# A change to a kernel

A Trainium2 kernel in Tile. Each change is traced through the code before it is run; then its result is given, and at the end why.

## The inputs

From the reference program:

~~~python
D_MODEL = 1024
BATCH = 1
SEQ = 512
DEPTH = 1
D_RNN = 1344
RNN_BLOCKS = 16
RNN_BLOCK_W = D_RNN // RNN_BLOCKS
RNN_CONV_W = 4
LRU_C = 8.0
N_HEADS = 16
N_KV = 4
HEAD_DIM = 64
GROUP = N_HEADS // N_KV
CMP_LEN = 32
CMP_STRIDE = 16
CMP_HIDDEN = 128
SEL_LEN = 64
N_SELECT = 16
WINDOW = 512
Q_BLOCK = 64
D_FF = 3 * D_MODEL
FFN_CONV_W = 3
EPS = 1e-6
NEG = -1e30
FORCE = 1e6
kernel_name = 'hybrid_rglru_nsa_convffn'
_drawn_inputs = setup_inputs
def setup_inputs(seed: int = 0) -> dict:
    key = jax.random.key(seed)
    k = jax.random.split(key, 28)
    def nrm(kk, shape, scale):
        return jax.random.normal(kk, shape, jnp.float32) * scale
    d, hd = D_MODEL, HEAD_DIM
    n_in = 2 * D_RNN + N_HEADS * hd + 6 * N_KV * hd + 3 * N_HEADS + 2 * d
    u = jax.random.uniform(k[9], (D_RNN,), jnp.float32, 0.9, 0.999)
    sg = u ** (1.0 / LRU_C)
    lam = jnp.log(sg) - jnp.log1p(-sg)
    return {
        'x': nrm(k[0], (BATCH, SEQ, d), 1.0),
        'norm1_g': 1.0 + nrm(k[1], (d,), 0.02),
        'w_in': nrm(k[2], (d, n_in), d ** -0.5),
        'rnn_conv_w': nrm(k[3], (RNN_CONV_W, D_RNN), RNN_CONV_W ** -0.5),
        'rnn_conv_b': nrm(k[4], (D_RNN,), 0.02),
        'rg_w_a': nrm(k[5], (RNN_BLOCKS, RNN_BLOCK_W, RNN_BLOCK_W), RNN_BLOCK_W ** -0.5),
        'rg_b_a': nrm(k[6], (D_RNN,), 0.02),
        'rg_w_x': nrm(k[7], (RNN_BLOCKS, RNN_BLOCK_W, RNN_BLOCK_W), RNN_BLOCK_W ** -0.5),
        'rg_b_x': nrm(k[8], (D_RNN,), 0.02),
        'lru_lambda': lam,
        'w_rnn_out': nrm(k[10], (D_RNN, d), D_RNN ** -0.5),
        'q_norm_g': 1.0 + nrm(k[11], (hd,), 0.02),
        'k_cmp_norm_g': 1.0 + nrm(k[12], (hd,), 0.02),
        'k_slc_norm_g': 1.0 + nrm(k[13], (hd,), 0.02),
        'k_win_norm_g': 1.0 + nrm(k[14], (hd,), 0.02),
        'cmp_pe_k': nrm(k[15], (CMP_LEN, hd), 0.1),
        'cmp_w1_k': nrm(k[16], (CMP_LEN * hd, CMP_HIDDEN), (CMP_LEN * hd) ** -0.5),
        'cmp_w2_k': nrm(k[17], (CMP_HIDDEN, hd), CMP_HIDDEN ** -0.5),
        'cmp_pe_v': nrm(k[18], (CMP_LEN, hd), 0.1),
        'cmp_w1_v': nrm(k[19], (CMP_LEN * hd, CMP_HIDDEN), (CMP_LEN * hd) ** -0.5),
        'cmp_w2_v': nrm(k[20], (CMP_HIDDEN, hd), CMP_HIDDEN ** -0.5),
        'w_attn_out': nrm(k[21], (N_HEADS * hd, d), (N_HEADS * hd) ** -0.5),
        'w_out': nrm(k[22], (d, d), d ** -0.5),
        'norm2_g': 1.0 + nrm(k[23], (d,), 0.02),
        'w_up': nrm(k[24], (d, 2 * D_FF), d ** -0.5),
        'ffn_conv_w': nrm(k[25], (FFN_CONV_W, 2 * D_FF), FFN_CONV_W ** -0.5),
        'ffn_conv_b': nrm(k[26], (2 * D_FF,), 0.02),
        'w_down': nrm(k[27], (D_FF, d), D_FF ** -0.5),
    }
def setup_inputs(seed=0):
    import zlib
    import numpy as np
    out = dict(_drawn_inputs(seed))
    spreads = {}
    factors = {'norm1_g': 6.662,
     'rg_b_a': 24.75,
     'rg_b_x': 8.0,
     'q_norm_g': 8.0,
     'k_cmp_norm_g': 50.155,
     'k_slc_norm_g': 8.0,
     'k_win_norm_g': 8.0,
     'cmp_pe_k': 8.0,
     'cmp_pe_v': 27.536,
     'norm2_g': 15.532,
     'ffn_conv_b': 15.375,
     'rnn_conv_b': 3.635}
    for name, (base, spread) in spreads.items():
        noise = np.random.default_rng([zlib.crc32(name.encode()), seed]).standard_normal(out[name].shape)
        drawn = base * np.exp(spread * noise) if base else spread * noise
        out[name] = jnp.asarray(drawn.astype(out[name].dtype))
    for name, factor in factors.items():
        out[name] = (out[name] * factor).astype(out[name].dtype)
    return out
~~~

## The kernel

This version passes the check below. Parts that the changes do not touch are left out, as marked.

~~~python
from contextlib import ExitStack, nullcontext
import numpy as np
import concourse.bass as bass
import concourse.tile as tile
from concourse import mybir
F32 = mybir.dt.float32
F32R = mybir.dt.float32r
I32 = mybir.dt.int32
AF = mybir.ActivationFunctionType
ALU = mybir.AluOpType
AX = mybir.AxisListType
PSUM = bass.MemoryType.PSUM
S = 512
D = 1024
D_RNN = 1344
D_FF = 3072
CH = 126
NCH = 11
NEG = -8e30
EPS = 1e-6
KO = D // 128
FC = D_FF // 128
# ... lines 23 to 35 left out
LAG = 2
STEPS = (1, 1, 2, 2, 0, 0)
CMP_AT, CSTEP = 3, 4
MS_L0, MS_L, KL1, KL2, QN_L = 4, 3, 12, 14, 6
MS1, RT1, SQ_W = 3, 9, 4
VP0 = 4
HPRI = 200
# ... lines 43 to 48 stand in the diff
RNN_STEPS = ("rx0 rx1 rx2 rx3 rg0 rx4 rx5 rg1 scan0 rgate0 rgate1 rg2 rgate2 rgate3 rx6 gelu0 rx7 rgate4 rgate5 rg3 "
             "scan1 rx8 rx9 rgate6 rx10 rgate7 gelu1 rgate8 rg4 rg5 scan2 rgate9 gelu2")
RNN_STEPS = [(s.rstrip("0123456789"), int(s.lstrip("abcdefghijklmnopqrstuvwxyz"))) for s in RNN_STEPS.split()]
MERGE = ("roa0 roa1 roa2 rob0 a0 a1 roa3 b0 b1 roa4 rob1 a2 b2 roa5 a3 b3 roa6 rob2 a4 b4 a5 b5 roa7 rob3 "
         "a6 b6 a7 b7").split()
def weight_plan():
    p = [("kc", 0, 1024), ("kc", 1, 1024), ("vc", 0, 1024), ("vc", 1, 1024)]
    p += [("ks", 0, 1024), ("kw", 0, 1024), ("w1k", 0, 1024), ("w1k", 1, 1024), ("q", 0, 1024)]
    p += [("w1v", 0, 1024), ("w1v", 1, 1024), ("q", 1, 1024), ("w2", 0, 192)]
    p += [("v0", 0, 912), ("v0", 1, 912), ("v0", 2, 608)]
    for k, c in FILLS:
        if k == "k":
            p += [("ks", c, 1024), ("kw", c, 1024)]
        elif k == "v":
            p += [("v1", 0, 1024), ("v1", 1, 1024)]
        elif k in ("q", "mga", "mgr"):
            p.append((k, c, 1024))
    p += [("ao", c, 1024) for c in range(8)]
    p += [(k, c, 256 if (k, c) == ("rg", 5) else 1024) for k, c in RNN_STEPS if k not in ("scan", "gelu")]
    for step in MERGE:
        p += [(step[:3], int(step[3:]), 1024)] if step[:2] == "ro" else []
    p += [("wo", c, 1024) for c in range(8)]
    for j in range(NPL):
        p += [("up", j, 1024), ("up", FC + j, 1024)]
# ... lines 73 to 79 stand in the diff
def drain(g):
    while True:
        try:
            next(g)
        except StopIteration as e:
            return e.value
def rows(c):
    return min(CH, D_RNN - CH * c)
class Kern:
    def __init__(self, tc, nc, a, out):
        self.tc, self.nc, self.a, self.out = tc, nc, a, out
        self.wpos = 0
        self.wpri = 0
        self.pool_lo = False
        self.wready = {}
        self.sum_steps = self.sums()
        self.sum_at = SUM_AT
        self.sum_done = NPL - 1
        self.rp2 = None
    def wtiles(self, rp=None, one=True):
        one = one and rp is not None
        raw = (rp or self.wp).tile([128, 1024], F32, name="wraw", bufs=1 if one else 2)
        hi = self.wp.tile([128, 1024], F32R, name="whi", bufs=3)
        lo = self.wp.tile([128, 1024], F32R, name="wlo", bufs=3)
        return raw, hi, lo
    def _wprep(self, i, rp=None, pri=None):
        nc = self.nc
        name, c, n = PLAN[i]
        more = self.rp2 if rp is None and i % 2 else None
# ... lines 109 to 114 stand in the diff
        if name in ("u1", "u2", "u3"):
            while self.sum_done < c:
                next(self.sum_steps)
            s = lambda n: self.ws[c][32 * n:32 * n + 32].rearrange("r (p x) -> (r p) x", p=4)
# ... lines 119 to 129 stand in the diff
        with self.tc.high_priority(self.wpri if pri is None else pri):
            self.last_hi = nc.scalar.copy(hi[:, :n], raw[:, :n])
            if self.pool_lo and (name, c) not in DVE_LO:
                for o in range(0, n, 256):
                    e = slice(o, min(o + 256, n))
                    nc.gpsimd.tensor_sub(lo[:, e], raw[:, e], hi[:, e].bitcast(F32))
            else:
                e = 512 if name == "rob" else n
                nc.vector.tensor_sub(lo[:, :e], raw[:, :e], hi[:, :e].bitcast(F32))
        if name == "rob":
            r = rows(NCH - 1)
            b = lambda x: x[:r, 512:].rearrange("p (m b c) -> p m b c", m=2, b=2)[:, :, 1]
            with self.tc.high_priority(HPRI):
                nc.vector.tensor_sub(b(hi), b(raw), b(hi).bitcast(F32))
        if name == "rg" and n == 1024:
            x = hi[:, 512:]
            with self.tc.high_priority(HPRI):
                nc.scalar.activation(x, x.bitcast(F32), AF.Copy, scale=self.cc[:, C_HL:C_HL + 1])
                nc.vector.scalar_tensor_tensor(x, lo[:, 512:].bitcast(F32), self.cc[:, C_HL + 1:C_HL + 2],
                                               x.bitcast(F32), ALU.mult, ALU.add)
        self.wready[(name, c)] = (hi, lo)
    def w(self, name, c, ahead=1):
        i = WIDX[(name, c)]
        while self.wpos <= min(i + ahead, len(PLAN) - 1):
            self._wprep(self.wpos)
            self.wpos += 1
        return self.wready.pop((name, c))
    def mm3(self, ps, wt, cols, rhs, first, last, rows=128):
        nc = self.nc
        wh, wl = (w[:rows, cols] for w in wt)
        xh, xl = (x[:rows] for x in rhs)
        nc.tensor.matmul(ps, wh, xh, start=first, stop=False)
        nc.tensor.matmul(ps, wh, xl, start=False, stop=False)
        nc.tensor.matmul(ps, wl, xh, start=False, stop=last)
    def proj_g(self, name, c):
        wt = self.w(name, c)
        ps = self.mmps()
        for k in range(KO):
            self.mm3(ps, wt, slice(128 * k, 128 * k + 128), (self.xh[:, k], self.xl[:, k]), k == 0, k == KO - 1)
            yield
        return ps
    def mmps(self):
        if self.early is None:
            return self.ps.tile([128, S], F32, name="mm", bufs=self.mmb)
        tag = EARLY[self.early]
        self.early += 1
        return self.ps.tile([128, S], F32, name="em", tag={"m": "mm", "S": "S"}[tag], bufs={"m": 2, "S": 3}[tag])
    def proj(self, name, c):
        return drain(self.proj_g(name, c))
    def split(self, hi, lo, src):
        self.nc.scalar.copy(hi, src)
        self.nc.vector.tensor_sub(lo, src, hi.bitcast(F32))
    def rsqrt(self, y, m, t):
        v = self.nc.vector
        v.tensor_scalar(y.bitcast(I32), m.bitcast(I32), -0.5, 1597463007.0, op0=ALU.mult, op1=ALU.add)
        v.tensor_mul(t, y, y)
        v.tensor_mul(t, t, m)
        v.scalar_tensor_tensor(t, t, -10.0 / 3, t, ALU.add, ALU.mult)
        v.scalar_tensor_tensor(y, t, 5.0, y, ALU.add, ALU.mult)
        v.tensor_mul(t, y, y)
        v.scalar_tensor_tensor(t, t, -0.5 * (3.0 / 8) ** 3, m, ALU.mult, ALU.mult)
        v.scalar_tensor_tensor(y, t, 1.5 * 3.0 / 8, y, ALU.add, ALU.mult)
    def norm_in(self, k, x, gcol):
# ... lines 193 to 195 left out
        return nc.vector.scalar_tensor_tensor(self.xl[:, k], x, g, self.xh[:, k].bitcast(F32), ALU.mult, ALU.subtract)
    def norm_sq(self, k, x, pool):
# ... lines 198 to 201 left out
        else:
            sq = pool.tile([128, S], F32, name="sq", bufs=2)
            nc.scalar.activation(sq, x, AF.Square)
            nc.gpsimd.tensor_tensor(self.sqa, self.sqa, sq, ALU.add)
    def build(self):
        tc, nc, a = self.tc, self.nc, self.a
        tp = lambda name, **kw: tc.tile_pool(name=name, bufs=1, reuse_waits="tile", **kw)
        L = ExitStack()
        with L:
            L.enter_context(tp("rpad", side="right")).tile([128, 56], F32, name="rpad")
            self.cst = L.enter_context(tp("cst"))
            self.wp = L.enter_context(tp("wp"))
            xp = self.xp = L.enter_context(tp("xp"))
            drp = self.drp = L.enter_context(tc.tile_pool(name="drp", bufs=1, space=bass.MemoryType.DRAM))
            self.mg = {}
            for n in ("mga", "mgr"):
                for c in range(8):
                    self.mg[n, c] = drp.tile([128, S], F32, name=f"{n}{c}")
# ... lines 220 to 228 left out
            R2 = ExitStack()
            with R2:
                with tp("at") as self.at, ExitStack() as at_ps, tc.manual_schedule(engines={mybir.EngineType.PE}):
                    self.ps = at_ps.enter_context(tp("psA", space=PSUM))
                    self.mmb = 2
                    self.early = 0
                    with tp("ea1", side="right") as self.ea:
                        pss = self.norm1()
                    with tp("ea2", side="right") as self.ea:
                        self.before_heads(pss)
                    self.early = None
                    otp = R2.enter_context(tp("otp", side="right"))
                    self.ot = otp.tile([128, KO, S], F32, name="ot")
                    self.mgo = at_ps.enter_context(tp("mgo"))
                    self.pool_lo = True
                    with tp("hd") as self.hd:
                        fills = self.heads()
                    otl = R2.enter_context(tp("otl", side="right"))
                    self.out_split(otl)
                    for _ in fills:
                        self.tick()
                    self.pool_lo = False
                mgp = L.enter_context(tp("mgp"))
                self.ma = mgp.tile([128, KO, S], F32, name="ma")
                PB = ExitStack()
                self.ps = PB.enter_context(tp("psB", space=PSUM))
                self.mmb = 7
                with tp("xr") as self.xr:
                    self.attn_out()
            with tp("hgp", side="right") as self.hgp:
                self.hgh, self.hgl = {}, {}
                self.wpri = HPRI
                with tp("rnn") as self.rn:
                    self.rnn()
                self.wpri = 0
                with tp("mrg") as self.mr:
# ... lines 265 to 267 left out
                    self.xn = mgp.tile([128, KO, S], F32, name="xn", tag="ma")
                    self.w_out()
            with tp("ff") as self.ff, tc.manual_schedule(engines={mybir.EngineType.PE}):
                self.ffn()
            PB.close()
    def run(self, g):
        while True:
# ... lines 275 to 279 left out
    def norm1(self):
        nc, a, at = self.nc, self.a, self.ea
# ... lines 282 to 290 left out
        c = [slice(n * j, n * j + n) for j in range(4)]
# ... lines 292 to 295 left out
        for _ in range(10):
            nc.tensor.matmul(msp, warm[:, 0:128], warm, start=True, stop=True)
        nc.vector.memset(self.ones.bitcast(F32), 1.0)
        pss = [self.mmps() for _ in range(2)]
        for j in range(4):
            for i in range(2):
                k = 2 * j + i
                raw, hi, lo = wt[i]
                self.split(hi[:, c[j]], lo[:, c[j]], raw[:, c[j]])
                xl = self.norm_in(k, x[:, k], P_G1)
                if i == 1:
                    for kk in (k - 1, k):
                        o = slice(128 * kk, 128 * kk + 128)
# ... lines 309 to 329 left out
        def token_rstd():
            ms = msp[:, 0:8].rearrange("p (t c) -> p t c", t=4)
# ... lines 332 to 353 left out
        nc, at = self.nc, self.at
# ... lines 355 to 361 left out
        self.pool_lo = True
# ... lines 363 to 371 left out
        for _ in range(VP0):
# ... lines 373 to 388 left out
        return self.ps.tile(shape, F32, name="sp", tag=tag, bufs=n)
    def heads(self):
# ... lines 391 to 400 left out
        for _ in range(6):
            next(S0, None)
            fill(1)
        cs = self.cmp_scores(0)
        drain(cs)
# ... lines 406 to 413 left out
        for h in range(16):
            nx = self.scores(h + 1) if h < 15 else iter(())
            at = self.attend(h, cur, mid)
            for step, ns in enumerate(STEPS):
# ... lines 418 to 420 left out
                if step == CMP_AT and h % 4 == 3 and h < 15:
                    cs = self.cmp_scores(h // 4 + 1)
# ... lines 423 to 426 left out
            if h < 15:
                cur = drain(nx)
# ... lines 429 to 453 left out
    def compress_in(self, kind, pss):
        nc, at = self.nc, self.ea
# ... lines 456 to 467 left out
        flat = lambda t: t.rearrange("p g m q -> p (g m q)")
# ... lines 469 to 478 left out
        nc, at = self.nc, self.ea
        ch = getattr(self, "ch" + kind)
        ps = self.mmps()[:, 0:272].rearrange("p (s g i) -> p s g i", s=2, g=4)
# ... lines 482 to 510 left out
    def compress_out(self):
        nc, at, keep = self.nc, self.ea, self.at
        w2h, w2l = self.w("w2", 0)
        hk, (hv, hvl) = self.hk, self.hv
        ps = self.mmps()[:, 0:256].rearrange("p (g d) -> p g d", g=4)
# ... lines 516 to 524 left out
        ps = self.mmps()[:, 0:128]
        self.mm3(ps, (w2h, w2l), slice(0, 128), (hk[:, 0], hk[:, 1]), True, True)
        kc = at.tile([128, 128], F32, name="kcn")
        k2 = at.tile([128, 128], F32, name="kc2")
# ... lines 529 to 533 left out
        def rest():
            ms = self.ps.tile([128, 128], F32, name="T", bufs=2)
# ... lines 536 to 542 left out
    def head_ms(self, ps, dst):
        nc, at = self.nc, self.at
# ... lines 545 to 547 left out
        def rest():
            ms = self.short_ps([128, 4, 2])
# ... lines 550 to 555 left out
        nc, at = self.nc, self.at
# ... lines 557 to 563 left out
    def k_pair(self, p):
        nc, at = self.nc, self.at
        raws = []
        msb = at.tile([128, 4, 4], F32, name="kms", bufs=2)
        for x, name in enumerate(("ks", "kw")):
            ps = yield from self.proj_g(name, p)
            raw = at.tile([128, S], F32, name="kraw", bufs=2)
# ... lines 571 to 592 left out
    def k_fin(self, g, x):
        nc, at = self.nc, self.at
# ... lines 595 to 597 left out
        raw = self.kraw[g // 2][x]
# ... lines 599 to 606 left out
        nc, at = self.nc, self.at
        ps = yield from self.proj_g("q", c)
# ... lines 609 to 623 left out
        nc, at = self.nc, self.at
# ... lines 625 to 656 left out
        nc, at = self.nc, self.at
# ... lines 658 to 660 left out
            ps = self.ps.tile([128, n], F32, name="mm", bufs=self.mmb)
# ... lines 662 to 671 left out
    def cmp_scores(self, g):
        nc, at = self.nc, self.at
        s = self.hd.tile([128, 4, 4, 32], F32, name="cs", bufs=1)
        lo = self.hd.tile([128, 4, 4, 32], F32, name="cl", bufs=1)
        for r2 in range(2):
            ps = self.ps.tile([128, 2, 4, 64], F32, name="S", bufs=3)
# ... lines 678 to 688 left out
        s3 = s.rearrange("p r t i -> p (r t) i")
        m = self.hd.tile([128, 16], F32, name="cmx", bufs=2)
        nc.vector.tensor_reduce(m, s3, axis=AX.X, op=ALU.max)
# ... lines 692 to 698 left out
        nc.vector.tensor_reduce(sm, s3, axis=AX.X, op=ALU.add)
# ... lines 700 to 707 left out
    def cmp_probs(self, g):
        nc, at = self.nc, self.at
        p = self.cp
        T = self.ps.tile([128, S], F32, name="T", bufs=2)
# ... lines 712 to 725 left out
        nc, at = self.nc, self.at
# ... lines 727 to 739 left out
            ps = self.ps.tile([128, len(xs), n], F32, name="S", bufs=3)
# ... lines 741 to 759 left out
    def attend(self, h, s, mid):
        nc, at = self.nc, self.at
# ... lines 762 to 765 left out
        first = [True]
        def pv(lhsT, rhs, q0, last=False):
# ... lines 768 to 771 left out
        for bank in ([(0, 0)], [(0, 1), (0, 3)], [(1, 1), (1, 3)], [(1, 0)], [(0, 2), (1, 2)]):
            T = self.ps.tile([128, S], F32, name="T", bufs=2)
# ... lines 774 to 816 left out
    def attn_out(self):
# ... lines 818 to 823 left out
        for m in range(8):
            wt = self.w("ao", m)
            ps = self.ps.tile([128, S], F32, name="mm", bufs=self.mmb)
# ... lines 827 to 831 left out
            ins = nc.vector.tensor_mul(self.ma[:, m], ps, self.ma[:, m]).ins
# ... lines 833 to 870 left out
    def rnn(self):
# ... lines 872 to 876 left out
        def rx(c):
# ... lines 878 to 889 left out
            self.split(xch, xcl, xc)
            if (c ^ 1) < NCH:
                st[c ^ 1] = rn.tile([128, S], F32R, name="st", bufs=4)
                i = slice(0, 42) if c % 2 else slice(84, 126)
# ... lines 894 to 896 left out
        def gates(t, xs):
# ... lines 898 to 901 left out
            for o in range(n)[::-1]:
                for gi in range(2):
                    pss[o, gi] = self.ps.tile([128, S], F32, name="mm", bufs=self.mmb)
                    b = gi * n + o
                    self.mm3(pss[o, gi], wt, slice(128 * b, 128 * b + 128), xs[o][1:], True, n == 1, rows(2 * t + o))
            for o in range(n)[::-1]:
# ... lines 908 to 918 left out
                res.append((c, r, iv))
            return res
        def scan(batch):
            av = {}
            for c, r, iv in batch:
# ... lines 924 to 928 left out
                nc.vector.scalar_tensor_tensor(r, tm, 1.0, r, ALU.add, ALU.mult)
            for c, r, iv in batch:
                self.tab(r, r, AF.Sqrt, scale=-1.0)
                nc.vector.tensor_mul(iv, iv, r)
                nc.vector.tensor_tensor_scan(iv, av[c], iv, 0.0, ALU.mult, ALU.add)
                hc[c] = iv
        def rgate(c):
            ps = self.proj("rgate", c)
            gs[c] = self.hgp.tile([128, S], F32, name="g", tag=f"l{c}")
            if c < 8:
                self.last_g = nc.scalar.copy(gs[c], ps)
            else:
                with self.tc.high_priority(HPRI):
# ... lines 942 to 944 left out
        def gelu(cs):
            for c in cs:
# ... lines 947 to 952 left out
                self.split(self.hgh[c][:n], self.hgl[c][:n], hg[:n])
                if c == NCH - 1:
                    self.hgb = self.hgp.tile([128, S], F32R, name="hgb")
                    nc.scalar.copy(self.hgb[:n], hg[:n])
# ... lines 957 to 959 left out
        for step in RNN_STEPS:
# ... lines 961 to 963 left out
            elif kind == "rg":
                hs[n] = gates(n, [xs[c] for c in range(2 * n, min(2 * n + 2, NCH))])
            elif kind == "scan":
                scan(sum((hs[t] for t in range(2 * n, 2 * n + 2)), []))
            elif kind == "rgate":
# ... lines 969 to 971 left out
    def merge(self):
        nc, mr = self.nc, self.mr
        sg, ps = {}, {}
        def part(m, w, cs):
            for i, c in enumerate(cs):
                self.mm3(ps[m], w, slice(128 * i, 128 * i + 128), (self.hgh[c], self.hgl[c]), c == 0, False, CH)
        def early(m):
# ... lines 979 to 982 left out
            ps[m] = self.ps.tile([128, S], F32, name="mm", bufs=self.mmb)
            part(m, w, range(8))
        for step in MERGE:
# ... lines 986 to 988 left out
            elif kind == "rob":
                wh, wl = self.w("rob", m)
            elif kind == "a":
# ... lines 992 to 995 left out
            else:
# ... lines 997 to 1001 left out
                self.split(self.mh[:, m], self.ml[:, m], sg[m])
    def w_out(self):
        nc, mr = self.nc, self.mr
        for m in range(8):
            wt = self.w("wo", m)
            ps = self.ps.tile([128, S], F32, name="mm", bufs=self.mmb)
            for k in range(KO):
                self.mm3(ps, wt, slice(128 * k, 128 * k + 128), (self.mh[:, k], self.ml[:, k]), k == 0, k == KO - 1)
            xr = mr.tile([128, S], F32, name="xr", bufs=2)
            nc.sync.dma_start(xr, self.a["x"][:, m])
            nc.vector.tensor_add(self.xn[:, m], ps, xr)
        for m in range(8):
            self.norm_in(m, self.xn[:, m], P_G2)
        for m in range(8):
            self.norm_sq(m, self.xn[:, m], mr)
        self.wpri = HPRI
        man = self.tc.manual_schedule(engines={mybir.EngineType.PE})
        man.__enter__()
        ps = [self.proj("up", 0)]
        ms = self.ps.tile([128, S], F32, name="misc")[:, 0:8].rearrange("p (t c) -> p t c", t=4)
        for t in range(4):
            nc.tensor.matmul(ms[:, t], self.sqa[:, 128 * t:128 * t + 128], self.cc[:, C_ONE:C_ONE + 2],
# ... lines 1024 to 1027 left out
        with self.tc.high_priority(HPRI):
            nc.vector.tensor_scalar(m, ms[:, :, 0], 1.0 / D, EPS, op0=ALU.mult, op1=ALU.add)
            self.rsqrt(y, m, w)
            nc.scalar.copy(e, y.rearrange("p (t o) -> p t o", o=1).to_broadcast([128, 4, 128]))
        ps.append(self.proj("up", FC))
        with self.tc.high_priority(HPRI):
            pt = self.ps.tile([128, S], F32, name="mm", bufs=self.mmb)
            for t in range(4):
                nc.tensor.transpose(pt[:, 128 * t:128 * t + 128], e[:, t], self.ident)
            nc.scalar.copy(self.rstd, pt)
        man.__exit__(None, None, None)
        self.up0 = ps
    def sums(self):
        nc, a = self.nc, self.a
        self.ws = {}
        def first(j, h):
            if h == 0:
                self.ws[j] = self.drp.tile([128, 2048], F32, name=f"ws{j}")
            o = slice(64 * h, 64 * h + 64)
            nc.sync.dma_start(self.ws[j][o], a["wi"][j, o])
        def add(j, o, src):
            nc.gpsimd.dma_start(self.ws[j][o], src, accum_op=ALU.add, max_dma_last_dim=8192)
        js = list(range(NPL, FC))
        for n in range(len(js) + 3):
            for h in range(2):
                if n < len(js):
                    first(js[n], h)
                    yield
            if 0 <= n - 1 < len(js):
                add(js[n - 1], slice(0, 64), a["wa"][js[n - 1]])
            if 0 <= n - 2 < len(js):
                add(js[n - 2], slice(96, 128), self.ws[js[n - 2]][32:64])
            if 0 <= n - 3 < len(js):
# ... lines 1061 to 1066 stand in the diff
        nu = 2 * FC
        f = [ff.tile([128, 8, S], F32, name="f0")]
        fs = lambda j: f[j // 8][:, j % 8]
        npw = self.npw
        def conv(src, c, neg=False):
            tap = lambda j: npw[:, j * FC + c - FC:j * FC + c - FC + 1] if neg else pc(P_FW, j * nu + c)
            y = ff.tile([128, S], F32, name="y", bufs=4)
            nc.scalar.activation(y, src, AF.Identity, bias=pc(P_FB, c), scale=tap(2))
            for j in (1, 0):
                n = 2 - j
                nc.vector.scalar_tensor_tensor(y[:, n:], src[:, 0:S - n], tap(j), y[:, n:], ALU.mult, ALU.add)
            return y
        def plain(c):
            ps = self.up0.pop(0) if self.up0 else self.proj("up", c)
            nc.vector.tensor_mul(ps, ps, self.rstd)
            return conv(ps, c)
# ... lines 1083 to 1091 stand in the diff
                nc.vector.scalar_tensor_tensor(x[:, k], self.xn[:, k], pc(P_G2, k), self.rstd, ALU.mult, ALU.mult)
                if k % 4 == 3:
                    yield
            lo, hi = slice(0, 256), slice(256, 512)
            b11, b12, b21, b22 = x[:, 0:4, lo], x[:, 0:4, hi], x[:, 4:8, lo], x[:, 4:8, hi]
            t = lambda: tmp.tile([128, 4, 256], F32, name="t", bufs=3)
            op("b11", b11)
            t1 = t()
            nc.vector.tensor_sub(t1, b11, b12)
# ... lines 1101 to 1103 left out
            nc.vector.scalar_tensor_tensor(t2, t1, -1.0, b22, ALU.mult, ALU.subtract)
# ... lines 1105 to 1107 left out
            nc.vector.tensor_sub(t3, b22, b12)
            yield
            op("t3", t3)
            op("b22", b22)
# ... lines 1112 to 1114 left out
            nc.vector.scalar_tensor_tensor(t4, t2, -1.0, b21, ALU.mult, ALU.subtract)
# ... lines 1116 to 1118 left out
        def prod(ps, w, o, name, start=False):
            for k in range(4):
                c = slice(o + 128 * k, o + 128 * k + 128)
                xh, xl = (x[:, k] for x in SB[name])
                nc.tensor.matmul(ps, w[0][:, c], xh, start=start and k == 0, stop=False, skip_group_check=True)
                nc.tensor.matmul(ps, w[0][:, c], xl, start=False, stop=False, skip_group_check=True)
                nc.tensor.matmul(ps, w[1][:, c], xh, start=False, stop=(k == 3), skip_group_check=True)
        def seed(j):
            r0 = self.ps.tile([128, S], F32, name="mm", bufs=self.mmb)
            r1 = self.ps.tile([128, S], F32, name="mm", bufs=self.mmb)
            a, d, c, e = r0[:, 0:256], r0[:, 256:512], r1[:, 0:256], r1[:, 256:512]
            w = self.w("u1", j, WLEAD)
            prod(a, w, 0, "b11", True)
            prod(c, w, 512, "t2", True)
            w = self.w("u2", j, WLEAD)
# ... lines 1134 to 1141 stand in the diff
                nc.vector.tensor_tensor(c, e, ac, ALU.add)
                self.last_sum = nc.vector.tensor_tensor(e, c, ad[:, 256:512], ALU.add)
            return r0, r1
        def rest(j, r0, r1):
            w = self.w("u3", j, WLEAD)
            prod(r0[:, 256:512], w, 0, "b22")
            prod(r0[:, 0:256], w, 512, "b21")
            w = self.w("u4", j, WLEAD)
            prod(r1[:, 0:256], w, 0, "t4")
# ... lines 1151 to 1157 stand in the diff
                yg = plain(j)
                nc.scalar.activation(yg, yg, AF.Gelu_apprx_tanh)
                next(steps, None)
                gated(j, yg, plain(FC + j))
                next(steps, None)
# ... lines 1163 to 1213 stand in the diff
    sizes = [D_RNN, D_RNN, 1024] + [256] * 6 + [48, 1024, 1024]
    names = ["rx", "rgate", "q", "kc", "vc", "ks", "vs", "kw", "vw", "ng", "mgr", "mga"]
    wi, o = {}, 0
    for n, s in zip(names, sizes):
        wi[n] = w_in[:, o:o + s]
        o += s
    def kmaj(w):
        return w.reshape(-1, 128, w.shape[1]).transpose(1, 0, 2)
    chans = [slice(CH * c, min(CH * c + CH, D_RNN)) for c in range(NCH)]
# ... lines 1223 to 1234 left out
    def up(c):
        return kmaj(np.asarray(i["w_up"])[:, 128 * c:128 * c + 128])
    W = np.zeros((len(PLAN), 128, 1024), f)
    for t, (n, c, cols) in enumerate(PLAN):
        if n in ("rx", "rgate"):
            w = wi[n][:, chans[c]]
            if n == "rx":
                more = wi["rgate"][:, 1260:1304] if c == NCH - 1 else wi["rgate"][:, 1304 + 2 * c:1306 + 2 * c]
            else:
                more = wi["rgate"][:, 1324 + 2 * c:1326 + 2 * c]
            b = kmaj(np.concatenate([w, more], 1))
        elif n in ("q", "kc", "vc", "ks", "kw", "mgr", "mga"):
            b = kmaj(wi[n][:, 128 * c:128 * c + 128])
        elif n == "v0":
            v = np.concatenate([wi["vs"][:, :128], wi["vw"][:, :128], wi["ng"]], 1)
            b = kmaj(v)[:, 3 * c:3 * c + 3]
        elif n == "v1":
            v = np.concatenate([wi["vs"][:, 128:], wi["vw"][:, 128:]], 1)
            b = kmaj(v)[:, 4 * c:4 * c + 4]
        elif n in ("w1k", "w1v"):
            b = kmaj(np.asarray(i["cmp_w1_" + n[2]]))[:, 8 * c:8 * c + 8]
        elif n == "w2":
            w2k, w2v = np.asarray(i["cmp_w2_k"]), np.asarray(i["cmp_w2_v"])
            b = np.concatenate([w2k, w2k, w2v], 1)
        elif n == "ao":
            b = kmaj(np.asarray(i["w_attn_out"])[:, 128 * c:128 * c + 128])
        elif n == "rg":
            cs = range(2 * c, min(2 * c + 2, NCH))
            b = [gate_block(np.asarray(i[w]), co, co) for w in ("rg_w_a", "rg_w_x") for co in cs]
            if len(cs) == 2:
                for w in ("rg_w_a", "rg_w_x"):
                    for co in cs:
                        z = gate_block(np.asarray(i[w]), co, co ^ 1)
                        k = slice(84, 126) if co % 2 else slice(0, 42)
                        b.append(np.concatenate([z[k], z[k], z[k], np.zeros((2, 128), f)]))
            b = np.stack(b, 1)
        elif n == "roa":
            b = ro[:, :8, 128 * c:128 * c + 128]
        elif n == "rob":
            b = [ro[:, k, 128 * m:128 * m + 128] for m in (2 * c, 2 * c + 1) for k in (8, 9)]
            for m in (2 * c, 2 * c + 1):
                r = ro[:84, 10, 128 * m:128 * m + 128]
                z = np.zeros((2, 128), f)
                b += [np.concatenate([r, r[h:h + 42], z]) for h in (0, 42)]
            b = np.stack(b, 1)
        elif n == "wo":
            b = kmaj(np.asarray(i["w_out"])[:, 128 * c:128 * c + 128])
        elif n == "up":
            b = up(c)
        elif n == "u1":
            b = np.concatenate([up(c)[:, 0:4], np.zeros((128, 4, 128), f)], 1)
        elif n == "u2":
            continue
        elif n == "u3":
            b = np.concatenate([np.zeros((128, 4, 128), f), up(c)[:, 4:8]], 1)
# ... lines 1290 to 1296 stand in the diff
    for j in range(NPL, FC):
        g, v = up(j), up(FC + j)
        w0[j] = np.stack([g[:, 0:4], v[:, 0:4], g[:, 4:8], g[:, 0:4]])
        wa[j] = np.stack([v[:, 0:4], v[:, 4:8]])
    pp = np.zeros((128, NP_), f)
    pp[:, P_G1:P_G1 + 8] = np.asarray(i["norm1_g"]).reshape(8, 128).T
    pp[:, P_G2:P_G2 + 8] = np.asarray(i["norm2_g"]).reshape(8, 128).T
    for col, n in ((P_KS, "k_slc_norm_g"), (P_KW, "k_win_norm_g"), (P_KC, "k_cmp_norm_g"), (P_QG, "q_norm_g")):
        pp[:, col] = np.tile(np.asarray(i[n]), 2)
# ... lines 1306 to 1313 left out
    nu = 2 * FC
    for j in range(3):
        pp[:, P_FW + j * nu:P_FW + (j + 1) * nu] = np.asarray(i["ffn_conv_w"])[j].reshape(nu, 128).T
    pp[:, P_FB:P_FB + nu] = np.asarray(i["ffn_conv_b"]).reshape(nu, 128).T
# ... lines 1318 to 1332 left out
    def pe_pad(pe):
        p = np.asarray(pe).reshape(2, 8, 2, 64).transpose(2, 3, 1, 0).reshape(128, 1, 8, 2)
# ... lines 1335 to 1337 left out
    x = np.asarray(i["x"])[0].T.reshape(8, 128, S).transpose(1, 0, 2)
    arrays = {"w": W, "pp": pp, "cc": cc, "pek": pe_pad(i["cmp_pe_k"]), "pev": pe_pad(i["cmp_pe_v"]),
              "x": x, "wi": w0.reshape(FC, 128, 2048), "wa": wa.reshape(FC, 64, 2048)}
    return {k: np.ascontiguousarray(v) for k, v in arrays.items()}
def kernel(**inputs):
# ... lines 1343 to 1352 left out
    y = np.asarray(r.results[0]["out_0"])
    return np.ascontiguousarray(y.transpose(1, 0, 2).reshape(D, S).T)[None]
~~~

## The check

Each version is built for the chip and then run in the instruction-level simulator with its race detector on. The run must end, and the outputs must be finite and agree with the reference within bounds. A version can fail by a data race, a semaphore race, a deadlock, NaN or inf, wrong values, a read of memory that it has not written, or a refusal by the build. The simulator fills memory that was never written with NaN and refuses most reads of bytes that still belong to an earlier tile. Tile gives a tile its slot at its first write; tiles of one tag take their slots in the order in which the code first writes them, while other ready work may be reordered; a deadlock over slots is found when the kernel is built.

## Change 1, to the kernel above

~~~diff
--- before.py
+++ after.py
@@ -43,6 +43,9 @@
 DVE_LO = (("q", 0), ("w1v", 0))
 NPL = 6
 DLAST = 2
+def pair(n):
+    k = 8 * (n // 4) + n % 4
+    return k, k + 4
 SUM_AT, SUM_RATE = 20, ((43, 1.0), (66, 2.4), (82, 16.0), (116, 2.0), (999, 3.0))
 WLEAD = 2
 EARLY = "mmSSSmmSSmmm"
@@ -73,7 +76,10 @@
     p += [("u1", NPL, 1024), ("u2", NPL, 1024)]
     for j in range(NPL, FC):
         p += [("u1", j + 1, 1024), ("u2", j + 1, 1024)] * (j + 1 < FC) + [("u3", j, 1024), ("u4", j, 512)]
-    p += [("dn", c, 1024) for c in range(24)]
+    for n in range(FC // 2):
+        p += [("d1", n, 1024), ("d2", n, 1024)]
+    for n in range(FC // 2):
+        p += [("d3", n, 1024), ("d4", n, 512)]
     return p
 PLAN = weight_plan()
 WIDX = {(n, c): i for i, (n, c, _) in enumerate(PLAN)}
@@ -96,12 +102,19 @@
         self.sum_at = SUM_AT
         self.sum_done = NPL - 1
         self.rp2 = None
+        self.dpad = None
     def wtiles(self, rp=None, one=True):
         one = one and rp is not None
         raw = (rp or self.wp).tile([128, 1024], F32, name="wraw", bufs=1 if one else 2)
         hi = self.wp.tile([128, 1024], F32R, name="whi", bufs=3)
         lo = self.wp.tile([128, 1024], F32R, name="wlo", bufs=3)
         return raw, hi, lo
+    def dtiles(self, i):
+        own = (i - WIDX[("d1", 0)]) % 4 == 3
+        if own and not self.dpad:
+            self.dpad = self.dd.tile([128, 56], F32, name="dpad")
+        p, b = (self.dd, 1) if own else (self.wp, 3)
+        return [p.tile([128, 1024], F32R, name=t, bufs=b) for t in ("whi", "wlo")]
     def _wprep(self, i, rp=None, pri=None):
         nc = self.nc
         name, c, n = PLAN[i]
@@ -109,6 +122,14 @@
         if name == "w2":
             raw = self.ea.tile([128, n], F32, name="w2r")
             hi, lo = (self.wp.tile([128, 1024], F32R, name=t, bufs=3) for t in ("whi", "wlo"))
+        elif name in ("d1", "d2"):
+            if name == "d1" and 0 < c < FC // 2 - 1:
+                self.down_sums(c + 1)
+            raw = self.dn_raw.pop((name, c))
+            hi, lo = self.dtiles(i)
+        elif name in ("d3", "d4"):
+            raw = (more or self.wp).tile([128, 1024], F32, name="wraw", bufs=2)
+            hi, lo = self.dtiles(i)
         else:
             raw, hi, lo = self.wtiles(rp or more, more is None)
         w = self.a["w"][i, :, :n]
@@ -119,17 +140,25 @@
             q = {"u1": ((0, 512, w[:, 0:512]), (512, 1024, s(3))),
                  "u2": ((0, 512, s(0)), (512, 1024, s(1))),
                  "u3": ((0, 512, s(2)), (512, 1024, w[:, 512:1024]))}[name]
+        elif name in ("d1", "d2"):
+            q = ()
+        elif name == "d3":
+            s3 = self.dd.tile([128, 512], F32, name="s3", bufs=2)
+            nc.sync.dma_start(s3, self.ds[c])
+            q = ((512, 1024, w[:, 512:1024]),)
         else:
             q = ((0, n, w),)
         for o, e, src in q:
             dma = nc.sync.dma_start(raw[:, o:e], src)
-        while self.sum_at <= i:
+        if name == "d3":
+            nc.gpsimd.tensor_tensor(raw[:, 0:512], s3, raw[:, 512:1024], ALU.add)
+        while self.sum_at <= i and q:
             with self.tc.issue_after(dma.ins):
                 next(self.sum_steps, None)
             self.sum_at += next(r for n, r in SUM_RATE if self.sum_at < n)
         with self.tc.high_priority(self.wpri if pri is None else pri):
             self.last_hi = nc.scalar.copy(hi[:, :n], raw[:, :n])
-            if self.pool_lo and (name, c) not in DVE_LO:
+            if (self.pool_lo and (name, c) not in DVE_LO) or name == "d4":
                 for o in range(0, n, 256):
                     e = slice(o, min(o + 256, n))
                     nc.gpsimd.tensor_sub(lo[:, e], raw[:, e], hi[:, e].bitcast(F32))
@@ -1061,6 +1090,21 @@
                 add(js[n - 3], slice(64, 96), self.ws[js[n - 3]][96:128])
                 self.sum_done = js[n - 3]
             yield
+    def down_sums(self, n):
+        nc = self.nc
+        p, b = (self.fd, 1) if n == 0 else (self.dd, 2)
+        g = p.tile([128, 1024], F32, name="dg", bufs=b)
+        v = p.tile([128, 512], F32, name="dv", bufs=b)
+        s = p.tile([128, 1024], F32, name="ds", bufs=b)
+        i = WIDX[("d1", n)]
+        nc.sync.dma_start(g, self.a["w"][i])
+        nc.sync.dma_start(v, self.a["w"][i + 1, :, 512:])
+        add = lambda o, x, y: nc.gpsimd.tensor_tensor(o, x, y, ALU.add)
+        add(s[:, 512:], g[:, 512:], v)
+        add(s[:, 0:512], g[:, 0:512], g[:, 512:])
+        add(g[:, 512:], g[:, 0:512], s[:, 512:])
+        nc.sync.dma_start(self.ds[n], g[:, 512:])
+        self.dn_raw[("d1", n)], self.dn_raw[("d2", n)] = g, s
     def ffn(self):
         nc, ff = self.nc, self.ff
         pc = lambda base, c: self.pp[:, base + c:base + c + 1]
@@ -1083,9 +1127,14 @@
         def gated(j, yg, yv):
             nc.gpsimd.tensor_mul(fs(j), yg, yv)
         SB = {}
-        ff.tile([128, 8], F32, name="opad")
+        FO = ExitStack()
+        tp = lambda name, **kw: self.tc.tile_pool(name=name, bufs=1, reuse_waits="tile", **kw)
+        for _ in range(4):
+            ff.tile([128, S], F32, name="y", bufs=4)
+        fo = FO.enter_context(tp("fo"))
+        fo.tile([128, 8], F32, name="opad")
         def op(name, src):
-            SB[name] = [ff.tile([128, 4, 256], F32R, name=name + h) for h in ("h", "l")]
+            SB[name] = [fo.tile([128, 4, 256], F32R, name=name + h) for h in ("h", "l")]
             self.split(*SB[name], src)
         def prep(x, tmp):
             for k in range(KO):
@@ -1134,8 +1183,8 @@
             prod(d, w, 512, "t1")
             prod(e, w, 0, "t3")
             with self.tc.high_priority(HPRI):
-                ad = ff.tile([128, S], F32, name="ad", bufs=2)
-                ac = ff.tile([128, 256], F32, name="ac", bufs=2)
+                ad = fo.tile([128, S], F32, name="ad", bufs=2)
+                ac = fo.tile([128, 256], F32, name="ac", bufs=2)
                 nc.scalar.copy(ad, r0)
                 nc.vector.tensor_tensor(ac, c, ad[:, 0:256], ALU.add)
                 nc.vector.tensor_tensor(d, d, ac, ALU.add)
@@ -1151,7 +1200,7 @@
             yg = conv(r0, j)
             nc.scalar.activation(yg, yg, AF.Gelu_apprx_tanh)
             gated(j, yg, conv(r1, FC + j, True))
-        with self.tc.tile_pool(name="xt", bufs=1, reuse_waits="tile") as xt:
+        with tp("xt", side="right") as xt:
             x = xt.tile([128, KO, S], F32, name="xs")
             steps = prep(x, xt)
             for j in range(NPL):
@@ -1163,51 +1212,137 @@
             for _ in steps:
                 pass
         f += [self.xp.tile([128, 8, S], F32, name="f" + t, tag=t) for t in ("xh", "xl")]
-        ff.tile([128, 56], F32, name="fpad")
-        with self.tc.tile_pool(name="fd", bufs=1, reuse_waits="tile") as fd:
-            self.rp2 = fd
+        self.dn_raw = {}
+        self.ds = [self.drp.tile([128, 512], F32, name=f"dn{n}") for n in range(FC // 2)]
+        with tp("fd", side="right") as fd:
+            self.fd = self.rp2 = fd
+            fd.tile([128, 8], F32, name="fdpad")
             part = seed(NPL)
             for j in range(NPL, FC):
                 nx = seed(j + 1) if j + 1 < FC else None
+                if nx is None:
+                    self.down_sums(0)
+                    first = self.down_ops(0, fd, 1, fs)
                 rest(j, *part)
                 part = nx
-            self.down(fd, fs)
-    def down(self, fd, fs):
-        nc = self.nc
-        ps = [self.ps.tile([128, S], F32, name="mm", bufs=self.mmb) for _ in range(7)]
-        ps.append(self.ps.tile([128, S], F32, name="misc"))
-        ops = {}
-        def get(k):
-            w = self.w("dn", k, 2 if k < 2 else 1)
-            h, l = (fd.tile([128, S], F32R, name=n, bufs=4) for n in ("fh", "fl"))
-            nc.scalar.copy(h, fs(k))
-            with self.tc.issue_after(self.last_sum.ins):
-                nc.vector.tensor_sub(l, fs(k), h.bitcast(F32))
-            ops[k] = (w, (h, l))
-        def mm(m, k, c=slice(0, S)):
-            w, x = ops[k]
-            self.mm3(ps[m][:, c], w, slice(128 * m, 128 * m + 128), [t[:, c] for t in x], k == 0, k == FC - 1 and c.stop == S)
-        get(0)
-        get(1)
-        for ms in (range(0, 4), range(4, 8)):
-            for k in range(2):
-                for m in ms:
-                    mm(m, k)
-        for k in range(2, FC - DLAST):
-            get(k)
-            for m in range(8):
-                mm(m, k)
-        for k in range(FC - DLAST, FC):
-            get(k)
-        for m in range(8):
+            FO.close()
+            with tp("dd") as self.dd:
+                self.down(fs, first)
+    def down_ops(self, n, pool, bufs, fs):
+        nc, v = self.nc, self.nc.vector
+        k1, k2 = pair(n)
+        f1, f2 = fs(k1), fs(k2)
+        b11, b12, b22 = f1[:, 0:256], f1[:, 256:512], f2[:, 256:512]
+        t = pool.tile([128, 2, 256], F32, name="dt", bufs=bufs)
+        h, l = (pool.tile([128, 4, 256], F32R, name=x, bufs=bufs) for x in ("dh", "dl"))
+        flat = lambda x: x.rearrange("p a c -> p (a c)")
+        v.tensor_sub(t[:, 0], b11, b12)
+        nc.gpsimd.tensor_tensor(t[:, 1], b22, b12, ALU.subtract)
+        v.scalar_tensor_tensor(b12, t[:, 0], -1.0, b22, ALU.mult, ALU.subtract)
+        self.split(flat(h[:, 0:2]), flat(l[:, 0:2]), f1)
+        self.split(flat(h[:, 2:4]), flat(l[:, 2:4]), flat(t))
+        return h, l
+    def down_ops2(self, n, pool, bufs, fs):
+        nc, v = self.nc, self.nc.vector
+        k1, k2 = pair(n)
+        f1, f2 = fs(k1), fs(k2)
+        h, l = (pool.tile([128, 4, 256], F32R, name=x, bufs=bufs) for x in ("dh", "dl"))
+        flat = lambda x: x.rearrange("p a c -> p (a c)")
+        v.scalar_tensor_tensor(f1[:, 0:256], f1[:, 256:512], -1.0, f2[:, 0:256], ALU.mult, ALU.subtract)
+        self.split(flat(h[:, 0:2]), flat(l[:, 0:2]), f2)
+        self.split(h[:, 2], l[:, 2], f1[:, 0:256])
+        return h, l
+    def down(self, fs, first):
+        nc, dd = self.nc, self.dd
+        N, lo, hi = FC // 2, slice(0, 256), slice(256, 512)
+        banks = [self.ps.tile([128, S], F32, name="mm", bufs=self.mmb) for _ in range(7)]
+        banks.append(self.ps.tile([128, S], F32, name="misc"))
+        r = [(banks[2 * p], banks[2 * p + 1]) for p in range(4)]
+        dd.tile([128, 8], F32, name="ddpad")
+        X = {0: first, 1: self.down_ops(1, dd, 2, fs)}
+        self.down_sums(1)
+        W = {}
+        def mm(ps, w, o, x, i, start=False, stop=False):
+            c = slice(o, o + 128)
+            nc.tensor.matmul(ps, w[0][:, c], x[0][:, i], start=start, stop=False, skip_group_check=True)
+            nc.tensor.matmul(ps, w[0][:, c], x[1][:, i], start=False, stop=False, skip_group_check=True)
+            nc.tensor.matmul(ps, w[1][:, c], x[0][:, i], start=False, stop=stop, skip_group_check=True)
+        def get1(n):
+            if n not in X:
+                X[n] = self.down_ops(n, dd, 2, fs)
+            W[n] = self.w("d1", n, WLEAD), self.w("d2", n, WLEAD)
+        def one(p, n):
+            (w1, w2), x, (r0, r1), o = W[n], X[n], r[p], 128 * p
+            last = n == N - 1
+            mm(r0[:, lo], w1, o, x, 0, n == 0, last)
+            mm(r1[:, lo], w1, 512 + o, x, 1, n == 0, last)
+            mm(r0[:, hi], w2, 512 + o, x, 2, False, last)
+            mm(r1[:, hi], w2, o, x, 3, False, last)
+        def mix(p):
+            r0, r1 = r[p]
+            a, d, c, e = r0[:, lo], r0[:, hi], r1[:, lo], r1[:, hi]
+            with self.tc.high_priority(HPRI):
+                ad = dd.tile([128, S], F32, name="ad", bufs=2)
+                ac = dd.tile([128, 256], F32, name="ac", bufs=2)
+                nc.scalar.copy(ad, r0)
+                nc.vector.tensor_tensor(ac, c, ad[:, lo], ALU.add)
+                nc.vector.tensor_tensor(d, d, ac, ALU.add)
+                nc.vector.tensor_tensor(c, e, ac, ALU.add)
+                nc.vector.tensor_tensor(e, c, ad[:, hi], ALU.add)
+        def get2(n):
+            X[n] = self.down_ops2(n, *((dd, 2) if n else (self.fd, 1)), fs)
+            W[n] = self.w("d3", n, WLEAD), self.w("d4", n, WLEAD)
+        def two(p, n, which="dac"):
+            (w3, w4), x, (r0, r1), o = W[n], X[n], r[p], 128 * p
+            last = n == N - 1
+            for s in which:
+                if s == "d":
+                    mm(r0[:, hi], w3, o, x, 1, False, last)
+                elif s == "a":
+                    mm(r0[:, lo], w3, 512 + o, x, 0, False, last)
+                else:
+                    mm(r1[:, lo], w4, o, x, 2, False, last)
+        def store(p, j, cs):
+            m = p + 4 * j
             o = self.ff.tile([128, S], F32, name="y", bufs=4)
-            cs = (slice(0, S),) if m < 7 else (slice(0, S // 2), slice(S // 2, S))
             for c in cs:
-                for k in range(FC - DLAST, FC):
-                    mm(m, k, c)
-            for c in cs:
-                nc.vector.tensor_add(o[:, c], ps[m][:, c], self.xn[:, m, c])
+                if j:
+                    nc.vector.tensor_sub(o[:, c], self.xn[:, m, c], r[p][1][:, c])
+                else:
+                    nc.vector.tensor_add(o[:, c], r[p][0][:, c], self.xn[:, m, c])
                 nc.sync.dma_start(self.out[:, m, c], o[:, c])
+        for n in range(N - DLAST):
+            get1(n)
+            for p in range(4):
+                one(p, n)
+        for n in range(N - DLAST, N):
+            get1(n)
+        for p in range(4):
+            for n in range(N - DLAST, N):
+                one(p, n)
+            mix(p)
+        get2(0)
+        get2(1)
+        for p in range(4):
+            for n in range(2):
+                two(p, n)
+        for n in range(2, N - DLAST):
+            get2(n)
+            for p in range(4):
+                two(p, n)
+        for n in range(N - DLAST, N):
+            get2(n)
+        for p in range(3):
+            for n in range(N - DLAST, N):
+                two(p, n)
+            store(p, 0, (slice(0, S),))
+            store(p, 1, (slice(0, S),))
+        for s in "cda":
+            for n in range(N - DLAST, N):
+                two(3, n, s)
+            if s == "c":
+                store(3, 1, (slice(0, S),))
+        store(3, 0, (hi, lo))
 def lay_out(i):
     f = np.float32
     w_in = np.asarray(i["w_in"])
@@ -1290,7 +1425,13 @@
         elif n == "u4":
             b = up(FC + c)[:, 4:8]
         else:
-            b = np.asarray(i["w_down"])[128 * c:128 * c + 128]
+            k1, k2 = pair(c)
+            b = np.array(np.asarray(i["w_down"])[128 * k1:128 * k1 + 128] if n == "d1" else
+                         np.asarray(i["w_down"])[128 * k2:128 * k2 + 128])
+            if n == "d3":
+                b = np.concatenate([b[:, 512:], b[:, :512]], 1)
+            elif n == "d4":
+                b = b[:, 512:]
         W[t, :, :cols] = b.reshape(128, cols)
     w0 = np.zeros((FC, 4, 128, 4, 128), f)
     wa = np.zeros((FC, 2, 128, 4, 128), f)
~~~

### Trace

1. Hunks in order.
- `pair(n)`: maps n to chunks k and k+4.
- `weight_plan`: 24 `dn` entries become d1/d2 pairs, then d3/d4 pairs, 48 in all.
- `__init__`, `dtiles`: every fourth weight takes `whi`/`wlo` from pool `dd` (1 buffer), the others from `wp` (3).
- `_wprep`: d1/d2 take prepared raws from `dn_raw`; d3 adds `s3` to the raw tile; d4's low part goes to GpSimd.
- `down_sums`: weight sums on GpSimd, one spilled to DRAM tile `ds[n]`.
- `ffn`: `fo` holds operands and `ad`/`ac`; `xt` and `fd` go to the right side; `dd` replaces `fo`.
- `down_ops`, `down_ops2`, `down`: a seven-product scheme over four bank pairs.
- `lay_out`: packing of w_down.

2. `pair`: n=0 gives (0,4), n=3 (3,7), n=4 (8,12), n=11 (19,23). All 24 chunks occur once, and both members share one f tile.

3. Do the products give the right sums? Let A11, A21 be the two column halves of chunk k1, A12, A22 those of k2, and B the token halves. `down_ops` gives t0 = B11-B12, t1 = B22-B12, then b12 becomes B12-B11-B22. X is [B11, B12-B11-B22, B11-B12, B22-B12]. `down_sums` gives s = [A11+A21, A21+A22] and g = [A11, A11+A21+A22]. With the second output half negated, this is Winograd's form: A21 and A22 enter as -A21 and -A22, so S1, S2 and S3 are -(A21+A22), -(A11+A21+A22) and A11+A21. S1 and S2 meet operands whose signs are flipped too, so both products are right.

4. `one`: r0 lo gets A11·B11 (P1), r1 lo gets P6, r0 hi gets P5, r1 hi gets P7. `mix`: `ac` = P1+P6 = U2; d = P5+U2; c = P7+U2 = U3; e = U3+P5. These are the Winograd partials.

5. `two`: d adds S4·B22, where `s3` is A11+A21+A22 and raw[512:] is A12, so S4 = A12-S2. a adds A12·B21. c adds A22·T4, and f1 lo becomes -f1hi-B21 = T2-B21 = T4, while U3-P4 with A22 negated is U3+A22·T4. r1 therefore holds the negated second half, and `tensor_sub(o, xn, r1)` restores the sign. Does the missing negation in `lay_out` matter? No: the plain sums supply the signs.

6. Layout: d1 is k1's rows; d2, d3 and d4 are k2's. d3 is [A22, A12] and only columns 512 onward are loaded, which is A12. d4 is 512 wide and its PLAN count is 512. `down_sums` reads `self.a["w"][i]` (d1) and columns 512 onward of entry i+1 (A22). `np.array` only copies.

7. PSUM bits: at n=0 `mm(r0[:, lo], ..., n == 0)` clears the bank, and r0 hi follows without start, finding clear bits and overwriting; r1 is alike. VectorE leaves the bits alone, as the Trainium skill's PSUM page states, so after `mix` the bits are set and `two` accumulates on the written values. Each VectorE operation in `mix` reads one PSUM tensor beside an SBUF one, in fp32. The 7 `mm` tiles plus `misc` make 8 banks, first written in allocation order by `one(0..3, 0)`.

8. First preparation: is d1 0 needed before its sums exist? In `rest(23)`, `w("u3", 23, 2)` prepares through d1 0 and `w("u4", 23, 2)` through d2 0. `down_sums(0)` stands just before `rest`. `dtiles` offsets 0 and 1 are not own, so `self.dd` is not touched yet. At `get1(0)` offset 2 is d1 1, whose raw came from `down_sums(1)` in `down`; offset 3 uses `dd`, which is open.

9. Sums chain: preparing d1 c calls `down_sums(c+1)` for c=1..10, so 2..11 exist. `down_sums(3)` wants the `dg` slot of 1 and the `ds` slot of 1; both raws were split when d1 1 and d2 1 were prepared, earlier in the code. In `down_sums`, the overwrite of g[:,512:] comes after both of its reads and Tile orders it. The spill to `self.ds[n]` is a tracked DRAM tile and is read only by d3 n.

10. Weight slots: at pair n offsets 2n to 2n+3 are live, four tiles, three in `wp` and one own. Middle trip n=2: offsets 4, 5, 6 in `wp`, 7 own; 7 needs 3, whose readers are `one(p, 1)`, already issued. At `get1(11)` offset 24 wants the slot of 20 before `one(p, 10)` is written. Is that a cycle? Those matmuls need offsets 20 to 23, X[10], X[11] and their own banks, none of which depends on 24, and PE never waits for a `mix` of another pair. So 20 is released. `get2(1)` asking for 28 and 29 is the same case: `two(p, 0)` needs 24 and 25 only. Offset 27 (own) follows 23, read by `one(3, 11)`. Last: 46 follows 42 and 47 follows 43, both read at n=9.

11. Operand slots: dd's `dh`/`dl` have two buffers; X[11] follows X[9], already consumed. X[0] uses fd's single buffer, and `down_ops2(0)` rewrites it after all of `one(p, 0)`. h[:,3] stays unwritten in `down_ops2`, and `two` reads indices 0, 1 and 2 only.

12. `_wprep` flow: d1/d2 set `q = ()`, so `dma` is unbound; `while self.sum_at <= i and q` does not enter. For d3 `q` is nonempty. d4's GpSimd subtraction reads and writes SBUF only, in chunks of 256.

13. In-place f updates: f1 hi is overwritten after GpSimd and VectorE read b12, an order Tile records. f2 is untouched until `down_ops2`. f0 and f4, used by `down_ops(0)`, were written by `gated` for j below 6.

14. Space: `fd` is dt 2048 + dh 4096 + dl 4096 + dg 4096 + dv 2048 + ds 4096 + wraw 8192 = 28,672, plus a 32-byte pad. `xt` in the same place is xs 16,384 + three t 12,288 = 28,672. `fd` is 32 bytes more than `xt`, but `fpad`, 224 bytes in `ff`, is gone, so the total is 192 bytes under a peak the earlier code already built. `dd`: whi/wlo 8, dg/dv/ds 20, dh/dl 16, dt 4, ad/ac 6, s3 4 = 58 KiB plus 256 bytes, inside `fo`'s 62 KiB (seven operand pairs of 8 KiB plus 6). The absolute limit depends on lines left out.

15. Pools: `fo` is the top of the left side when `FO.close()` runs, since `fd` and `xt` are on the right. `ff`'s `y` tag is declared before `fo` opens, and those unwritten tiles hold no slot. The `dd` tiles reuse `fo` bytes, and under reuse_waits="tile" each waits only for the users of its own bytes, some of them `rest(23)`'s reads, which depend on nothing in `dd`.

16. Stores: `store(3, 1)` follows c on both last n; `store(3, 0)` follows d and a. Every output column of every m is written once.

17. Weighing: no step leaves a fault standing. The riskiest new access is accumulation in `two` onto banks rewritten by `mix`, closed by the bits that `one` set and by Tile's bank order. Remaining doubt is the rounding of the longer sums. The forecast is a pass.

Verdict before the run: it passes the check (chance of passing: 83 in 100).

### Result

The version passed the check.

## Why change 1 passed

A near version deadlocked:

~~~text
DeadlockException: Deadlock detected!
Tile wraw_10689 (needed by I-10694, InstDMACopy from kernel.py::142) is waiting for a slot of tag 'wraw' (without tag= or offset=, a tile's tag is its name) of pool 'fd' (bufs=2); all of that tag's slots are held by wraw_10521, wraw_10667.
Tile wraw_10698 (needed by I-10701, InstDMACopy from kernel.py::142) is waiting for a slot of tag 'wraw' (without tag= or offset=, a tile's tag is its name) of pool 'wp' (bufs=2); all of that tag's slots are held by wraw_10530, wraw_10676.
[cut]
~~~

From that version to this one (the hunks that bear on the fault; 4 others are left out):

~~~diff
--- before.py
+++ after.py
@@ -103,4 +103,5 @@
         self.sum_done = NPL - 1
         self.rp2 = None
+        self.dpad = None
     def wtiles(self, rp=None, one=True):
         one = one and rp is not None
@@ -109,4 +110,10 @@
         lo = self.wp.tile([128, 1024], F32R, name="wlo", bufs=3)
         return raw, hi, lo
+    def dtiles(self, i):
+        own = (i - WIDX[("d1", 0)]) % 4 == 3
+        if own and not self.dpad:
+            self.dpad = self.dd.tile([128, 56], F32, name="dpad")
+        p, b = (self.dd, 1) if own else (self.wp, 3)
+        return [p.tile([128, 1024], F32R, name=t, bufs=b) for t in ("whi", "wlo")]
     def _wprep(self, i, rp=None, pri=None):
         nc = self.nc
@@ -120,5 +127,8 @@
                 self.down_sums(c + 1)
             raw = self.dn_raw.pop((name, c))
-            hi, lo = (self.wp.tile([128, 1024], F32R, name=t, bufs=3) for t in ("whi", "wlo"))
+            hi, lo = self.dtiles(i)
+        elif name in ("d3", "d4"):
+            raw = (more or self.wp).tile([128, 1024], F32, name="wraw", bufs=2)
+            hi, lo = self.dtiles(i)
         else:
             raw, hi, lo = self.wtiles(rp or more, more is None)
@@ -1302,11 +1312,5 @@
                     nc.vector.tensor_add(o[:, c], r[p][0][:, c], self.xn[:, m, c])
                 nc.sync.dma_start(self.out[:, m, c], o[:, c])
-        get1(0)
-        get1(1)
-        for ps in ((0, 1), (2, 3)):
-            for n in range(2):
-                for p in ps:
-                    one(p, n)
-        for n in range(2, N - DLAST):
+        for n in range(N - DLAST):
             get1(n)
             for p in range(4):
~~~

The easiest place to break is the slots of `whi`/`wlo`. In the tail `get1(10)` and `get1(11)` run first, then `for n in range(N - DLAST, N): one(p, n)` for each `p`. PE follows code order there (`manual_schedule`), so `one(0, 11)` precedes `one(3, 10)`, and four weights, offsets 20 to 23, must be live at once. `wp` has three slots; `dtiles` gives every offset with remainder 3 a slot in `dd`, which makes four. The `get2` pairs need the same.

The near version had only the three in `wp`. Its opening ran `one(0, 1)`, which needs offset 3, before `one(2, 0)` and `one(3, 0)`, which still read offset 0; offset 3 wanted that slot. The tail repeats this with 23 and 20.

The message names the consequence: `wraw` slots of `fd` and `wp`, both held. In the second phase only d3/d4 take `wraw`, so these are likely raws whose split waits for a `whi`/`wlo` slot. The listing is cut and does not name `whi` or say which block stuck. The deciding rule is the code's buffer counts and PE order, with Tile's slot rule.

On a chip. No chip run of this version is shown, and a pass in the simulator leaves that open.

The trace in hindsight. The forecast was right. Step 10 decided it: it counted four live tiles, three in `wp` and one own, and asked whether the prefetch forms a cycle.

One clause of step 10 is false: "`two(p, 0)` needs 24 and 25 only". For `p` from 1 on it also stands behind `two(p-1, 1)` on PE, which needs 26 and 27. None of these needs 28 or 29, so the conclusion holds.

The result settles step 14's open space limit and, for the check's inputs, the rounding doubt of step 17. Steps 14 and 15 rested partly on left-out lines.

To carry over. When a two-phase matmul loop interleaves two weight pairs per output block in fixed PE order, count the weight tiles live together against the slots of their tag, tail blocks included.
